# A change to a kernel

A Trainium2 kernel in raw Bass. Each change is traced through the code before it is run; then its result is given, and at the end why.

## The inputs

From the reference program:

~~~python
D_MODEL = 1024
BATCH = 1
SEQ = 1024
DEPTH = 1
DEC_BATCH = 8
DEC_SEQ = 4
PAST_LEN = 256
PAGE_SIZE = 128
H_M = 4
DH_M = 128
W_M = H_M * DH_M
CHUNK = 64
F_BIAS_LO = 3.0
F_BIAS_HI = 6.0
H_D = 4
DQK_D = 64
DV_D = 2 * DQK_D
W_D = H_D * DV_D
Q_BLOCK = 128
D_FF = 2816
CONV_W = 3
EPS = 1e-6
IN_SIZES = (W_M, W_M, W_M, W_M, 2 * H_M, H_D * 2 * DQK_D, H_D * 2 * DQK_D, W_D, D_MODEL, D_MODEL)
D_IN = 4 * W_M + 2 * H_M + 2 * H_D * 2 * DQK_D + W_D + 2 * D_MODEL
kernel_name = 'hybrid_mlstm_diffattn_convffn_step'
~~~

The reference program's inputs, by name, type and shape:

~~~text
x_prompt: float32 [1, 1024, 1024]
x_sample: float32 [8, 4, 1024]
c_prompt: float32 [1, 1024]
c_sample: float32 [8, 1024]
cache_k: float32 [1, 20, 128, 4, 128]
cache_v: float32 [1, 20, 128, 4, 128]
page_table: int32 [8, 2]
state_C: float32 [1, 8, 4, 128, 128]
state_n: float32 [1, 8, 4, 128]
state_m: float32 [1, 8, 4]
state_conv: float32 [1, 8, 2, 2816]
w_ada: float32 [1, 1024, 6144]
b_ada: float32 [1, 6144]
g_pre_mix: float32 [1, 1024]
g_post_mix: float32 [1, 1024]
w_in: float32 [1, 1024, 5640]
b_if: float32 [1, 8]
g_mlstm: float32 [1, 512]
lambda_q1: float32 [1, 64]
lambda_k1: float32 [1, 64]
lambda_q2: float32 [1, 64]
lambda_k2: float32 [1, 64]
g_diff: float32 [1, 512]
w_proj_m: float32 [1, 512, 1024]
w_proj_d: float32 [1, 512, 1024]
w_out: float32 [1, 1024, 1024]
g_pre_ffn: float32 [1, 1024]
g_post_ffn: float32 [1, 1024]
w_up: float32 [1, 1024, 5632]
conv_w: float32 [1, 3, 2816]
conv_b: float32 [1, 2816]
w_down: float32 [1, 2816, 1024]
~~~

## The kernel

This version passes the check below. Parts that the changes do not touch are left out, as marked.

~~~python
import math
from contextlib import ExitStack
import concourse.bass as bass
from concourse import mybir
from concourse.alu_op_type import AluOpType as ALU
ACT = mybir.ActivationFunctionType
F32 = mybir.dt.float32
F32R = mybir.dt.float32r
I32 = mybir.dt.int32
AX_X = mybir.AxisListType.X
P = 128
D_MODEL, SEQ, DEC_B, DEC_T, PAST, PAGE = 1024, 1024, 8, 4, 256, 128
H, DH, DQK, D_FF, CONV_W = 4, 128, 64, 2816, 3
W_MIX = H * DH
D_IN = 4 * W_MIX + 2 * H + 3 * W_MIX + 2 * D_MODEL
EPS = 1e-6
LAM_INIT = 0.8 - 0.6 * math.exp(0.0)
NEG = -1e30
TS = DEC_B * DEC_T
T = SEQ + TS
NTB, TB = 3, T // 3
KT = D_MODEL // P
NCH = SEQ // P
NTT = NCH + 1
FT = D_FF // P
NPG = PAST // PAGE
CW = 2048
NC_ = 256
ADA_CHUNKS = 6 * D_MODEL // NC_
TOK_C = TS + 1
Z_MQ, Z_MK, Z_MV, Z_DQ, Z_DK, Z_DV, Z_MO, Z_GM, Z_GD = 0, 4, 8, 12, 16, 20, 24, 28, 36
# ... lines 32 to 40 left out
def build(nc, ins, outs):
    I, O = ins, outs
# ... lines 43 to 45 left out
    def sb(name, shape, dt=F32):
        return cur[0].enter_context(nc.sbuf_tensor(name, shape, dt))
    def sem(name):
        return base.enter_context(nc.semaphore(name))
# ... lines 50 to 58 left out
    GATES = scratch("gate_scratch", (2, TOK_C, D_MODEL))
# ... lines 60 to 66 left out
    X1 = scratch("x1_scratch", (T, D_MODEL))
    ps = base.enter_context(nc.psum_tensor("ps", [P, 8, 512], F32))
    w_raw = sb("w_raw", [P, 2, CW])
    w_hi = sb("w_hi", [P, 2, CW], F32R)
    w_lo = sb("w_lo", [P, 2, CW], F32R)
    ident = sb("ident", [P, P])
# ... lines 73 to 75 left out
    ones = sb("ones", [P, P])
    ada_t = sb("ada_t", [P, 4, KT, TOK_C])
    gain_t = sb("gain_t", [P, 2 * H])
    ff_t = sb("ff_t", [P, FT, 20])
    neg_lam = sb("neg_lam", [P, 1])
    minus_half = sb("minus_half", [P, NTT])
    same_seq = sb("same_seq", [P, DEC_B])
# ... lines 83 to 88 stand in the diff
    w_loaded = [sem("w_loaded0"), sem("w_loaded1")]
    w_hi_ready = sem("w_hi_ready")
    w_lo_ready = sem("w_lo_ready")
    tile_done = sem("tile_done")
    class Steps:
        def __init__(self, name, names):
            self.sem, self.at = sem(name), {n: i + 1 for i, n in enumerate(names)}
            self.next = 1
            assert len(self.at) == len(names)
        def done(self, ins_, name):
            assert self.at[name] == self.next, name
# ... lines 100 to 103 left out
    def load_chunk(sp, slot, src, kt, split_before=None):
        if split_before is not None:
            sp.wait_ge(w_lo_ready, split_before)
        sp.dma_start(w_raw[:, slot, :].rearrange("p (k n) -> p k n", k=kt), src).then_inc(w_loaded[slot], 16)
    def split_hi(act, slot, loads, tiles_before=None):
        act.wait_ge(w_loaded[slot], loads)
        if tiles_before is not None:
            act.wait_ge(tile_done, tiles_before)
        act.activation(w_hi[:, slot, :], w_raw[:, slot, :], ACT.Copy).then_inc(w_hi_ready, 1)
    def split_lo(dve, slot, chunks):
        dve.wait_ge(w_hi_ready, chunks)
        dve.tensor_tensor(w_lo[:, slot, :], w_raw[:, slot, :], w_hi[:, slot, :].bitcast(F32),
                          ALU.subtract).then_inc(w_lo_ready, 1)
    def products(kt):
        return [(k, w, a) for k in range(kt) for w, a in ((0, 0), (0, 1), (1, 0))]
    def gemm_tile(pe, slot, kt, cols, j, a_hi, a_lo, bank, rows_ready=None, first=1):
        w = [x[:, slot, :].rearrange("p (k n) -> p k n", k=kt) for x in (w_hi, w_lo)]
        order = products(kt)
        for n, (k, wi, ai) in enumerate(order):
            if rows_ready is not None and n % 3 == 0:
                pe.wait_ge(rows_ready, k + first)
            for b in range(NTB):
                mm = pe.matmul(ps[:, bank + b, 0:TB], w[wi][:, k, j * P:(j + 1) * P],
                               (a_hi, a_lo)[ai][:, k, b * TB:(b + 1) * TB],
                               start=(n == 0), stop=(n == len(order) - 1))
        mm.then_inc(tile_done, 1)
    def loads_of(n):
        return 16 * (n // 2 + 1)
# ... lines 132 to 180 left out
    def tile_rows(t):
        return P if t < NCH else TS
    def kt2(ap):
        return ap.rearrange("p (b k) n -> p b k n", b=2)
    def of_tokens(which, t):
        A = ada_t[:, which]
        return A[:, :, TS:TS + 1].broadcast_to((P, KT, P)) if t < NCH else A[:, :, 0:TS]
    def transposed_banks(b, r):
        return ps[:, b:b + 2, :].rearrange("p b (k n) -> p b k n", k=4)[:, :, :, 0:r]
    with ExitStack() as scope:
# ... lines 191 to 193 left out
        NCOND = DEC_B + 1
# ... lines 195 to 197 left out
        def at(name, first, shape, dt=F32):
# ... lines 199 to 221 left out
        R = H * NCH
        assert NCH == DEC_B
        b_if = sb("b_if", [R, 2])
        WID = (P, DEC_T)
# ... lines 226 to 231 left out
        rows = [sb(f"rows{g}", [R, 5, w]) for g, w in enumerate(WID)]
# ... lines 233 to 236 left out
        BA, BT, BG_, A_END = 6, 7, NC_, 16
        def bank3(b):
            return ps[:, b:b + 3, 0:TB]
        order = [(p, q) for q in range(4) for p in (0, 1)]
# ... lines 241 to 760 left out
    with ExitStack() as scope:
# ... lines 762 to 767 left out
        stat = sb("stat", [P, 2, 8])
# ... lines 769 to 771 left out
        cols = sb("cols", [P, SEQ])
        row_in = sb("row_in", [H * NCH, 5, P])
        out_z = sb("out_z", [P, 2, TB])
        BS, BO, BT, BZ = 0, 4, 5, 7
# ... lines 776 to 821 left out
            def _(pool):
                retire(pool, early_sems)
                for h in range(H):
                    pool.wait_ge(a_ms, h + 1)
                    pool.tensor_tensor(ssq[:, h % 2, 1, :], ssq[:, h % 2, 0, :], minus_half[:, 0:NCH], ALU.pow).then_inc(o_rstd, 1)
# ... lines 827 to 1018 left out
    HALF_B = DEC_B // 2
# ... lines 1020 to 1051 left out
    NEWC = NPG * PAGE
    NK = NEWC + TS
# ... lines 1054 to 1067 left out
        order = products(KT)
        for n, (k, wi, ai) in enumerate(order):
# ... lines 1070 to 1085 left out
    with ExitStack() as scope:
# ... lines 1087 to 1094 left out
        C = big
# ... lines 1096 to 1104 left out
        at = sb("at", [P, NPG, H, DIAG])
# ... lines 1106 to 1171 left out
            def _(pool):
                pos.done(pool.memset(at[:], 0.0), "at0")
                pos.done(pool.memset(q_pad[:], 0.0), "q0")
                pos.done(pool.memset(mq_pad[:], 0.0), "mq0")
                dvs.wait(pool, "o_ms")
                pos.done(pool.tensor_tensor(o_s[:, 2:3], o_s[:, 1:2], minus_half[:, 0:1], ALU.pow), "pow_o")
                dvs.wait(pool, "ms")
                pos.done(pool.tensor_tensor(nq[:, 3:4], nq[:, 2:3], minus_half[:, 0:1], ALU.pow), "pow_h")
# ... lines 1180 to 1488 left out
    M_AT = nc.sbuf_base
    BRANCH_AT = M_AT + 4 * KT * T
# ... lines 1491 to 1494 left out
    with ExitStack() as scope:
        cur[0] = scope
        LS = 3
# ... lines 1498 to 1514 left out
        BK, BV, BS, BN, BC, BO, BG = 0, 1, 2, 3, 5, 1, 7
# ... lines 1516 to 1527 left out
        with nc.Block() as block:
# ... lines 1529 to 1581 left out
                    npo.done(pool.tensor_tensor(den[:, c % 2, 3, :], den[:, c % 2, 2, :], minus_half[:, 0:H], ALU.pow), ("pow", c))
# ... lines 1583 to 1633 left out
            def _(dve):
# ... lines 1635 to 1651 left out
                    ndv.done(dve.tensor_tensor(own, bank4(BO), own, ALU.mult), ("cols", c))
# ... lines 1653 to 1699 left out
            def _(pe):
                def prepare(c):
# ... lines 1702 to 1705 left out
                    for h in range(H):
                        tr = pe.transpose(ps[:, BK, h * P:(h + 1) * P], mk[:, s, h], ident[:])
# ... lines 1708 to 1712 left out
                    for h in range(H):
                        tr = pe.transpose(ps[:, BV, h * P:(h + 1) * P], mv[:, s, h], ident[:])
# ... lines 1715 to 1717 left out
                    for h in range(H):
                        mm = pe.matmul(ps[:, BS, h * P:(h + 1) * P], mk[:, s, h], mq[:, s, h], start=True, stop=True)
                    npe.done(mm, ("s", c))
                def out_tr(c):
# ... lines 1722 to 1725 left out
                    for h in range(H):
                        tr = pe.transpose(ps[:, BO, h * P:(h + 1) * P], mix[:, c % 2, h], ident[:])
# ... lines 1728 to 1736 left out
                for c in CH:
# ... lines 1738 to 1746 left out
                    for h in range(H):
                        mm = pe.matmul(pair(BN, h), w_t[:, s, h], v_1[:, s, h], start=True, stop=(c == 0))
                        if c:
                            mm = pe.matmul(pair(BN, h), i_bc[:, c % LS, h], c_st[:, s, h], start=False, stop=True)
# ... lines 1751 to 1754 left out
                    for h in range(H):
                        mm = pe.matmul(pair(BC, h), k_w[:, s, h], v_1[:, s, h], start=True, stop=True)
                    npe.done(mm, ("cu", c))
# ... lines 1758 to 1762 left out
                for h in range(H):
                    tr = pe.transpose(ps[:, BK, h * P:(h + 1) * P], c_st[:, NCH % 2, h, 0:DH], ident[:])
                npe.done(tr, "c_tr")
                until(GATE_TILES)
    gate_loaded = [sem("gate_m_loaded"), sem("gate_d_loaded")]
    gated = [sem("gated_m"), sem("gated_d")]
    samples_hi, samples_lo = sem("samples_hi"), sem("samples_lo")
# ... lines 1770 to 1779 stand in the diff
    def by_bank(ap):
# ... lines 1781 to 1792 stand in the diff
                def gate_load(k):
                    if k:
                        sp.wait_ge(merged_lo, k)
                    sp.dma_start(gate[0][:], ZT[Z_GM + k]).then_inc(gate_loaded[0], 16)
                    if k:
                        sp.wait_ge(merged_sum, k)
                    sp.dma_start(gate[1][:], ZT[Z_GD + k]).then_inc(gate_loaded[1], 16)
                for h in range(2, H):
                    sp.dma_start(branch[:, H + h], BRANCH[h]).then_inc(n_br[h % 2], 16)
                gate_load(0)
# ... lines 1803 to 1808 stand in the diff
                        load_chunk(sp, 0, w_cols(I["w_out"][0], 0), KT, OUT0 - 1)
                    if k == 5:
# ... lines 1811 to 1819 stand in the diff
                for k in range(KT):
                    if k == H:
                        split_hi(act, 1, loads_of(PROJ0 + 1), TILE4)
                    if k >= H + 2:
                        act.wait_ge(n_br[k % 2], 32)
                    act.activation(acts_hi[:, k, 0:SEQ], branch[:, k], ACT.Copy).then_inc(samples_hi, 1)
                for k in range(KT):
                    if k in (3, 7):
                        n = PROJ0 + 2 if k == 3 else OUT0
                        split_hi(act, 0, loads_of(n), TILE4 + 2 * k + 1)
# ... lines 1830 to 1840 stand in the diff
                dve.tensor_tensor(acts_lo[:, :, SEQ:T], branch_s[:], acts_hi[:, :, SEQ:T].bitcast(F32), ALU.subtract)\
                    .then_inc(samples_lo, 1)
                for k in range(KT):
                    if k == H:
                        split_lo(dve, 1, PROJ0 + 2)
                    dve.wait_ge(samples_hi, k + 2)
                    dve.tensor_tensor(acts_lo[:, k, 0:SEQ], branch[:, k], acts_hi[:, k, 0:SEQ].bitcast(F32), ALU.subtract)\
                        .then_inc(samples_lo, 1)
                for k in range(KT):
                    for g in range(2):
                        dve.wait_ge(gate_loaded[g], 16 * (k + 1))
                        dve.wait_ge(tile_done, TILE4 + 2 * k + g + 1)
                        dve.tensor_tensor(by_bank(gate[g][:]), by_bank(gate[g][:]), banks(3 * g), ALU.mult)\
                            .then_inc(gated[g], 1)
                        if g == 0 and k in (3, 7):
                            split_lo(dve, 0, PROJ0 + (3 if k == 3 else 5))
                    dve.wait_ge(gated[0], k + 1)
                    dve.wait_ge(gated[1], k + 1)
                    dve.tensor_tensor(gate[0][:], gate[0][:], gate[1][:], ALU.add).then_inc(merged_sum, 1)
                    if k in (3, 7):
                        split_lo(dve, 1, PROJ0 + (4 if k == 3 else 6))
# ... lines 1862 to 1872 stand in the diff
                    for g in range(2):
                        pe.wait_ge(w_lo_ready, PROJ0 + 2 * (k // 4) + g + 1)
                        if k:
# ... lines 1876 to 1889 stand in the diff
        xr_loaded = [sem(f"xr_loaded_{nm}{s}") for s in range(2)]
        yr_tp = sem(f"yr_tp_{nm}")
        yr_ss = sem(f"yr_ss_{nm}")
        yr_v = sem(f"yr_v_{nm}")
        yr_rstd = sem(f"yr_rstd_{nm}")
        yr_g = sem(f"yr_g_{nm}")
        yr_x = sem(f"yr_x_{nm}")
        yr_stored = [sem(f"yr_stored_{nm}{s}") for s in range(2)]
        if i == 0:
            h_ss, h_v, h_rstd = sem("h_ss"), sem("h_v"), sem("h_rstd")
            h_s, h_tp, h_m = sem("h_scaled"), sem("h_tp"), sem("h_mul")
            h_aff, h_hi, h_lo = sem("h_shifted"), sem("h_hi"), sem("h_lo")
        else:
            lv_tp, lv_rows = sem("lv_tp"), sem("lv_rows")
        with ExitStack() as scope:
            cur[0] = scope
            gain = sb(f"gain_{nm}", [P, 2, D_MODEL])
            xr = sb(f"xr_{nm}", [P, 2, D_MODEL])
            YS = 4
            yr = sb(f"yr_{nm}", [P, YS, D_MODEL])
            sqr = sb(f"sqr_{nm}", [P, D_MODEL], mybir.dt.bfloat16)
            stats = sb(f"stats_{nm}", [P, NTT, 6])
            if i == 0:
                hs = sb("hs", [P, 2, D_MODEL])
                h_a = sb("h_a", [P, 2, KT, P])
# ... lines 1915 to 1917 left out
            def halves(b, r):
                return ps[0:r, b:b + 2, :]
            def rows2(ap, r):
                return ap[0:r].rearrange("p (b n) -> p b n", b=2)
            with nc.Block() as block:
                @block.sync
                def _(sp):
# ... lines 1925 to 1942 left out
                def _(pe):
                    def y_rows(t):
# ... lines 1945 to 1949 left out
                        for k in range(KT):
                            tr = pe.transpose(ps[0:r, b + k // 4, k % 4 * P:(k % 4 + 1) * P],
                                              y_t[:, k, t * P:t * P + r], ident[:])
                        tr.then_inc(yr_tp, 1)
                    def h_cols(t):
                        r, b = tile_rows(t), 4 + 2 * (t % 2)
                        pe.wait_ge(h_s, t + 1)
                        if t >= 2:
                            pe.wait_ge(h_m, t - 1)
                        for k in range(KT):
                            tr = pe.transpose(ps[:, b + k // 4, k % 4 * P:k % 4 * P + r],
                                              hs[0:r, t % 2, k * P:(k + 1) * P], ident[0:r, 0:r])
                        tr.then_inc(h_tp, 1)
                    if i == 1:
                        for g in range(2):
                            if g:
                                pe.wait_ge(lv_rows, 1)
                            for f in range(16 * g, min(16 * g + 16, FT)):
                                tr = pe.transpose(ps[0:18, 4 + f % 16 // 4, f % 4 * P:(f % 4 + 1) * P], last_vals[:, f, :], ident[:])
# ... lines 1969 to 1980 left out
                def _(act):
                    def y_square(t):
                        r = tile_rows(t)
                        act.wait_ge(yr_tp, t + 1)
                        if t:
                            act.wait_ge(yr_ss, t)
                        if i == 0 and t >= 3:
                            act.wait_ge(h_ss, t - 2)
                        act.activation(rows2(sqr[:], r), halves(2 * (t % NB), r), ACT.Square,
                                       accum_out=stats[0:r, t, 0:1]).then_inc(yr_ss, 1)
                    def h_square(t):
                        r = tile_rows(t)
                        act.wait_ge(yr_x, t + 1)
                        act.wait_ge(yr_ss, min(t + 3, NTT))
                        if t + 2 >= NTT:
                            act.wait_ge(h_ss, t)
                        act.activation(sqr[0:r], yr[0:r, t % YS, :], ACT.Square, accum_out=stats[0:r, t, 3:4]).then_inc(h_ss, 1)
                    def h_scale(t):
                        r = tile_rows(t)
                        act.wait_ge(h_rstd, t + 1)
                        if t >= 2:
                            act.wait_ge(h_tp, t - 1)
                        act.activation(hs[0:r, t % 2, :], yr[0:r, t % YS, :], ACT.Copy, scale=stats[0:r, t, 5:6]).then_inc(h_s, 1)
                    def h_up(t):
                        r = tile_rows(t)
                        act.wait_ge(h_aff, t + 1)
                        act.activation(acts_hi[:, :, t * P:t * P + r], h_a[:, t % 2, :, 0:r], ACT.Copy).then_inc(h_hi, 1)
# ... lines 2008 to 2026 left out
                def _(dve):
                    dve.wait_ge(gain_loaded, 32)
                    def y_stat(t):
                        r = tile_rows(t)
                        dve.wait_ge(yr_ss, t + 1)
                        dve.tensor_scalar(stats[0:r, t, 1:2], stats[0:r, t, 0:1], 1.0 / D_MODEL, EPS, ALU.mult, ALU.add).then_inc(yr_v, 1)
                    def y_out(t):
                        r, s = tile_rows(t), t % 2
                        yt = yr[:, t % YS, :]
                        dve.wait_ge(yr_rstd, t + 1)
                        if t >= YS:
                            dve.wait_ge(yr_stored[s], 16 * (t // 2))
                            if i == 0:
                                dve.wait_ge(h_s, t - YS + 1)
                        dve.scalar_tensor_tensor(out=rows2(yt, r), in0=halves(2 * (t % NB), r), scalar=stats[0:r, t, 2:3],
                                                 in1=rows2(gain[:, t // NCH, :], r), op0=ALU.mult, op1=ALU.mult).then_inc(yr_g, 1)
                        dve.wait_ge(xr_loaded[s], 16 * (t // 2 + 1))
                        dve.wait_ge(yr_g, t + 1)
                        dve.tensor_tensor(yt[0:r], yt[0:r], xr[0:r, s, :], ALU.add).then_inc(yr_x, 1)
                    def h_stat(t):
                        r = tile_rows(t)
                        dve.wait_ge(h_ss, t + 1)
                        dve.tensor_scalar(stats[0:r, t, 4:5], stats[0:r, t, 3:4], 1.0 / D_MODEL, EPS, ALU.mult, ALU.add).then_inc(h_v, 1)
                    def h_mul(t):
                        r = tile_rows(t)
                        dve.wait_ge(h_tp, t + 1)
                        if t >= 2:
                            dve.wait_ge(h_lo, t - 1)
                        dve.tensor_tensor(kt2(h_a[:, t % 2, :, 0:r]), transposed_banks(4 + 2 * (t % 2), r),
                                          kt2(of_tokens(2, t)), ALU.mult).then_inc(h_m, 1)
                    def h_low(t):
                        r = tile_rows(t)
                        dve.wait_ge(h_hi, t + 1)
                        dve.tensor_tensor(acts_lo[:, :, t * P:t * P + r], h_a[:, t % 2, :, 0:r],
                                          acts_hi[:, :, t * P:t * P + r].bitcast(F32), ALU.subtract).then_inc(h_lo, 1)
# ... lines 2062 to 2073 left out
                def _(pool):
                    def h_shift(t):
                        r = tile_rows(t)
                        pool.wait_ge(h_m, t + 1)
                        pool.tensor_tensor(h_a[:, t % 2, :, 0:r], h_a[:, t % 2, :, 0:r], of_tokens(3, t), ALU.add).then_inc(h_aff, 1)
                    for t in range(NTT + 4 if i == 0 else NTT):
                        if t < NTT:
                            r = tile_rows(t)
                            pool.wait_ge(yr_v, t + 1)
                            pool.tensor_tensor(stats[0:r, t, 2:3], stats[0:r, t, 1:2], minus_half[0:r, 0:1], ALU.pow).then_inc(yr_rstd, 1)
                        if i == 0 and 0 <= t - 2 < NTT:
                            r = tile_rows(t - 2)
                            pool.wait_ge(h_v, t - 1)
# ... lines 2087 to 2099 stand in the diff
    a_kept = sem("a_kept")
    f_conv = sem("f_conv")
    f_gelu = sem("f_gelu")
    f_mul = sem("f_mul")
    g_hi_s, g_lo_s = sem("g_hi"), sem("g_lo")
    f_add = sem("f_add")
    TAIL = CONV_W - 1
# ... lines 2107 to 2120 stand in the diff
            def parts(buf, b):
                return [(buf[:, TAIL:TAIL + 2 * TB].rearrange("p (b t) -> p b t", b=2), ps[:, b:b + 2, 0:TB]),
                        (buf[:, TAIL + 2 * TB:TAIL + SEQ], ps[:, b + 2, 0:EDGE]),
                        (seqs(buf)[:, :, TAIL:], ps[:, b + 2, EDGE:TB].rearrange("p (b t) -> p b t", b=DEC_B))]
            def tiles_at(i):
                return TILE6 + 4 + 12 * (i - 1)
            with nc.Block() as block:
                @block.sync
                def _(sp):
                    def down(i):
                        return I["w_down"][0].rearrange("(k p) n -> p k n", p=P)[:, bass.ds(2 * i, 2), :]
                    with sp.Fori(0, 2 * (NPAIR // 2) - 1, 2) as m:
                        for q in range(2):
                            i = m + 1 + q
                            n = FFN0 + 3 * m + 3 * q + 2
                            load_chunk(sp, q % 2, up_chunk(i, 0), KT, n - 1)
                            load_chunk(sp, (q + 1) % 2, down(i - 1), 2, n)
                            load_chunk(sp, q % 2, up_chunk(i, 1), KT, n + 1)
                    load_chunk(sp, 0, down(NPAIR - 1), 2, FFN0 + 3 * NPAIR - 2)
                @block.gpsimd
                def _(pool):
                    for j in range(2):
                        pool.memset(a_ext[j][:, 0:TAIL], 0.0).then_inc(a_state, 1)
                    for k in range(KT):
                        pool.memset(f_t[:, k, :], 0.0).then_inc(f_add, 1)
                    def pair(i, first):
# ... lines 2147 to 2154 left out
                        for j in range(2):
                            n = 2 * i + j
                            pool.wait_ge(a_evac, 3 * n + 3)
                            keep = last_vals[:, bass.ds(2 * i + j, 1), :].rearrange("p f n -> p (f n)")
                            pool.tensor_copy(keep[:, 0:TAIL], a_ext[j][:, SEQ:SEQ + TAIL]).then_inc(a_kept, 1)
                            pool.tensor_copy(keep[:, TAIL:].rearrange("p (b w) -> p b w", b=DEC_B),
                                             seqs(a_ext[j])[:, :, DEC_T:DEC_T + TAIL]).then_inc(a_kept, 1)
# ... lines 2162 to 2168 left out
                def _(act):
                    def a_tile(i, j, tile, first):
                        act.wait_ge(tile_done, tile)
# ... lines 2172 to 2174 left out
                        for dst, src in parts(a_ext[j], 3 * j):
                            act.activation(dst, src, ACT.Copy).then_inc(a_evac, 1)
                    def gelu(i, j):
                        act.wait_ge(f_conv, 3 * (2 * i + j) + 3)
                        act.activation(conv[j][:, TAIL:AX], conv[j][:, TAIL:AX], ACT.Gelu_apprx_tanh).then_inc(f_gelu, 1)
                    def g_up(i, j, tiles):
                        act.wait_ge(f_mul, 3 * (2 * i + j) + 3)
                        if tiles is not None:
                            act.wait_ge(tile_done, tiles)
                        act.activation(g_hi[:, j, 0:SEQ], conv[j][:, TAIL:TAIL + SEQ], ACT.Copy).then_inc(g_hi_s, 1)
# ... lines 2185 to 2191 stand in the diff
                    gelu(0, 1)
                    g_up(0, 0, None)
                    g_up(0, 1, None)
                    def pair(i, q, loads):
                        t0 = tiles_at(i)
                        split_hi(act, (q + 1) % 2, loads[0], t0)
# ... lines 2198 to 2200 left out
                        split_hi(act, q % 2, loads[1], t0 + 2)
                        gelu(i, 1)
                        split_hi(act, (q + 1) % 2, loads[2], t0 + 10)
# ... lines 2204 to 2210 left out
                def _(dve):
                    def conv_op(i, j, w, first=False):
                        n = 2 * i + j
                        if w == 0:
                            dve.wait_ge(a_evac, 3 * n + 3)
# ... lines 2216 to 2229 left out
                    def mul_b(i, j, tile):
                        dve.wait_ge(tile_done, tile)
# ... lines 2232 to 2234 left out
                    def g_low(i, j):
                        n = 2 * i + j
                        dve.wait_ge(g_hi_s, 2 * n + 1)
                        dve.tensor_tensor(g_lo[:, j, 0:SEQ], conv[j][:, TAIL:TAIL + SEQ], g_hi[:, j, 0:SEQ].bitcast(F32),
                                          ALU.subtract).then_inc(g_lo_s, 1)
                        dve.wait_ge(g_hi_s, 2 * n + 2)
                        dve.tensor_tensor(g_lo[:, j, SEQ:T].rearrange("p (b t) -> p b t", b=DEC_B), seqs(conv[j])[:, :, TAIL:],
                                          g_hi[:, j, SEQ:T].rearrange("p (b t) -> p b t", b=DEC_B).bitcast(F32),
                                          ALU.subtract).then_inc(g_lo_s, 1)
                    def add_down(k, tile, adds):
                        dve.wait_ge(tile_done, tile)
# ... lines 2246 to 2252 stand in the diff
                        conv_op(0, 1, w, True)
                    split_lo(dve, 0, FFN0 + 3)
                    for j in range(2):
                        mul_b(0, j, TILE6 + 3 + j)
                    for j in range(2):
                        g_low(0, j)
                    dve.wait_ge(f_add, KT)
                    def pair(i, q, n):
                        t0 = tiles_at(i)
                        split_lo(dve, (q + 1) % 2, n)
# ... lines 2263 to 2274 left out
                    with dve.Fori(0, 2 * (NPAIR // 2) - 1, 2) as m:
                        for q in range(2):
                            pair(m + 1 + q, q, FFN0 + 3 * m + 3 * q + 4)
# ... lines 2278 to 2280 left out
                def _(pe):
                    def down(i, slot, left, counts):
                        pe.wait_ge(g_lo_s, 4 * i + 4)
                        for k in range(KT):
                            if k < 2:
                                pe.wait_ge(left, counts[k])
                            else:
                                pe.wait_ge(f_add, KT * (i + 1) + k - 1)
                            gemm_tile(pe, slot, 2, D_MODEL, k, g_hi, g_lo, 3 * (k % 2))
                    def pair(i, q, n):
# ... lines 2291 to 2309 stand in the diff
                    pe.wait_ge(w_lo_ready, FFN0 + 3 * NPAIR)
                    down(NPAIR - 1, 0, f_mul, (6 * NPAIR - 3, 6 * NPAIR))
        post_norm(1, f_t, x1_rows, y_out_rows, last_vals)
    base.close()
_OUTS = [
    ("y_prompt", (1, SEQ, D_MODEL)), ("y_sample", (DEC_B, DEC_T, D_MODEL)),
# ... lines 2316 to 2322 left out
def kernel(**inputs):
# ... lines 2324 to 2329 left out
    for name, a in inputs.items():
        a = _np.ascontiguousarray(a)
        arrays[f"in_{name}"] = a
        ins[name] = nc.dram_tensor(f"in_{name}", a.shape, _mybir.dt.from_np(a.dtype), kind="ExternalInput").ap()
    for name, shape in _OUTS:
        outs[name] = nc.dram_tensor(f"out_{name}", shape, F32, kind="ExternalOutput").ap()
# ... lines 2336 to 2338 left out
~~~

## The check

Each version is built for the chip and then run in the instruction-level simulator with its race detector on. The run must end, and the outputs must be finite and agree with the reference within bounds. A version can fail by a data race, a semaphore race, a deadlock, NaN or inf, wrong values, a read of memory that it has not written, or a refusal by the build. The simulator fills memory that was never written with NaN and refuses most reads of bytes that still belong to an earlier tile.

## Change 1, to the kernel above

~~~diff
--- before.py
+++ after.py
@@ -83,6 +83,7 @@
     rows_t = sb("rows_t", [P, 5, H * NCH])
     decay_p = sb("decay_p", [P, H * NCH])
     branch_s = sb("branch_s", [P, KT, TS])
+    acts_hi_at = nc.sbuf_base
     acts_hi = sb("acts_hi", [P, KT, T], F32R)
     acts_lo_at = nc.sbuf_base
     acts_lo = sb("acts_lo", [P, KT, T], F32R)
@@ -1770,10 +1771,11 @@
     merged_sum = sem("merged_sum")
     merged_hi = sem("merged_hi")
     merged_lo = sem("merged_lo")
-    y_evac = [sem("y_evac_act"), sem("y_evac_dve")]
     OUT0, TILE5 = PROJ0 + 4, TILE4 + 2 * KT
     OUT_CHUNKS = D_MODEL // NC_
-    FFN0, TILE6 = OUT0 + OUT_CHUNKS, TILE5 + KT
+    HALF_OF = {(0, 0): 1, (1, 0): 2, (0, 1): 3, (1, 1): 4}
+    HALF_OF.update({(t, hf): 2 * t + hf + 1 for t in range(2, NTT) for hf in range(2)})
+    FFN0, TILE6 = OUT0 + OUT_CHUNKS, TILE5 + 2 * NTT
     WP = CW // 4
     def banks(b):
         return ps[:, b:b + NTB, 0:TB]
@@ -1781,12 +1783,47 @@
         return ap.rearrange("p (b t) -> p b t", b=NTB)
     def up_chunk(i, half):
         return w_cols(I["w_up"][0], half * D_FF + NC_ * i)
-    y_t = nc.alloc_sbuf_tensor_at("y_t", [P, KT, T], F32, offset=acts_lo_at)
+    def x_rows(t):
+        return I["x_prompt"][0, t * P:(t + 1) * P, :] if t < NCH else I["x_sample"].rearrange("b t d -> (b t) d")
+    def x1_rows(t):
+        return X1[t * P:t * P + tile_rows(t), :]
+    mg_hi = nc.alloc_sbuf_tensor_at("mg_hi", [P, KT, T], F32R, offset=M_AT)
+    mg_lo = nc.alloc_sbuf_tensor_at("mg_lo", [P, KT, T], F32R, offset=BRANCH_AT)
+    YS = 3
+    xw_hi = nc.alloc_sbuf_tensor_at("w_out_hi", [P, 2, CW], F32R, offset=acts_hi_at)
+    xw_lo = nc.alloc_sbuf_tensor_at("w_out_lo", [P, 2, CW], F32R, offset=acts_hi_at + 8 * CW)
+    yr = nc.alloc_sbuf_tensor_at("yr_mix", [P, YS, D_MODEL], F32, offset=acts_lo_at)
+    xr = nc.alloc_sbuf_tensor_at("xr_mix", [P, 2, D_MODEL], F32, offset=acts_lo_at + 4 * YS * D_MODEL)
+    hs = nc.alloc_sbuf_tensor_at("hs", [P, 2, D_MODEL], F32, offset=acts_lo_at + 4 * (YS + 2) * D_MODEL)
+    sqr = nc.alloc_sbuf_tensor_at("sqr_mix", [P, D_MODEL], mybir.dt.bfloat16, offset=acts_lo_at + 4 * (YS + 4) * D_MODEL)
+    gain_loaded = sem("gain_loaded")
+    xr_loaded = [sem("xr_loaded0"), sem("xr_loaded1")]
+    yr_ss, yr_v, yr_rstd = sem("yr_ss"), sem("yr_v"), sem("yr_rstd")
+    yr_g, yr_x = sem("yr_g"), sem("yr_x")
+    yr_stored = [sem(f"yr_stored{s}") for s in range(YS)]
+    h_ss, h_v, h_rstd = sem("h_ss"), sem("h_v"), sem("h_rstd")
+    h_s, h_tp, h_m = sem("h_scaled"), sem("h_tp"), sem("h_mul")
+    h_aff, h_hi, h_lo = sem("h_shifted"), sem("h_hi"), sem("h_lo")
+    def first_token(t):
+        return t * P if t < NCH else T - P
+    def token_rows(t):
+        return slice(0, P) if t < NCH else slice(P - TS, P)
+    def cols_of(t):
+        return slice(t * P, t * P + tile_rows(t))
     with ExitStack() as scope:
         cur[0] = scope
-        mg_hi = sb("mg_hi", [P, KT, T], F32R)
-        mg_lo = sb("mg_lo", [P, KT, T], F32R)
+        sb("merged_home", [P, 2 * KT * T])
+        h_a = nc.alloc_sbuf_tensor_at("h_a", [P, 2, KT, P], F32, offset=nc.sbuf_base)
         gate = [sb("gate_m", [P, T]), sb("gate_d", [P, T])]
+        gain = sb("gain_mix", [P, 2, D_MODEL])
+        stats = sb("stats_mix", [P, NTT, 6])
+        BH = 6
+        def y_banks(t):
+            return ps[token_rows(t), 2 * (t % 3):2 * (t % 3) + 2, :]
+        def halves(ap):
+            return ap.rearrange("p (b n) -> p b n", b=2)
+        def stat(t, i):
+            return stats[token_rows(t), t, i:i + 1]
         with nc.Block() as block:
             @block.sync
             def _(sp):
@@ -1803,6 +1840,8 @@
                 for g in range(2):
                     src = (I["w_proj_m"][0], I["w_proj_d"][0])[g].rearrange("(k p) n -> p k n", p=P)
                     load_chunk(sp, g, src[:, :, WP:2 * WP], W_MIX // P, PROJ0 + g + 1)
+                sp.dma_start(gain[:, 0, :], GATES[0, TS:TS + 1, :].broadcast_to((P, D_MODEL))).then_inc(gain_loaded, 16)
+                sp.dma_start(gain[P - TS:P, 1, :], GATES[0, 0:TS, :]).then_inc(gain_loaded, 16)
                 for k in range(1, KT):
                     gate_load(k)
                     if k == 4:
@@ -1811,9 +1850,39 @@
                         load_chunk(sp, 1, w_cols(I["w_out"][0], NC_), KT, OUT0)
                 for c in range(2, OUT_CHUNKS):
                     load_chunk(sp, c % 2, w_cols(I["w_out"][0], c * NC_), KT, OUT0 + c - 1)
+                def x_load(t):
+                    sp.dma_start(xr[token_rows(t), t % 2, :], x_rows(t)).then_inc(xr_loaded[t % 2], 16)
+                sp.wait_ge(tile_done, TILE5)
+                x_load(0)
+                x_load(1)
                 for half in range(2):
                     load_chunk(sp, half, up_chunk(0, half), KT, FFN0 - 1 + half)
+                for t in range(NTT):
+                    sp.wait_ge(yr_x, t + 1)
+                    sp.dma_start(x1_rows(t), yr[token_rows(t), t % YS, :]).then_inc(yr_stored[t % YS], 16)
+                    if t + 2 < NTT:
+                        x_load(t + 2)
                 sp.wait_ge(n_st, 16 * (H + 1))
+                for s in range(YS):
+                    sp.wait_ge(yr_stored[s], 16 * (NTT // YS))
+            @block.gpsimd
+            def _(pool):
+                def h_shift(t):
+                    r = tile_rows(t)
+                    pool.wait_ge(h_m, t + 1)
+                    pool.tensor_tensor(h_a[:, t % 2, :, 0:r], h_a[:, t % 2, :, 0:r], of_tokens(3, t), ALU.add).then_inc(h_aff, 1)
+                for t in range(NTT):
+                    half = minus_half[token_rows(t), 0:1]
+                    pool.wait_ge(yr_v, t + 1)
+                    pool.tensor_tensor(stat(t, 2), stat(t, 1), half, ALU.pow).then_inc(yr_rstd, 1)
+                    pool.wait_ge(yr_rstd, t + 1)
+                    if t:
+                        h_shift(t - 1)
+                        pool.wait_ge(h_aff, t)
+                    pool.wait_ge(h_v, t + 1)
+                    pool.tensor_tensor(stat(t, 5), stat(t, 4), half, ALU.pow).then_inc(h_rstd, 1)
+                    pool.wait_ge(h_rstd, t + 1)
+                h_shift(NTT - 1)
             @block.scalar
             def _(act):
                 act.activation(acts_hi[:, :, SEQ:T], branch_s[:], ACT.Copy).then_inc(samples_hi, 1)
@@ -1830,11 +1899,36 @@
                         split_hi(act, 1, loads_of(n + 1), TILE4 + 2 * k + 2)
                     act.wait_ge(merged_sum, k + 1)
                     act.activation(mg_hi[:, k, :], gate[0][:], ACT.Copy).then_inc(merged_hi, 1)
-                for c in range(OUT_CHUNKS):
-                    if c:
-                        split_hi(act, (c + 1) % 2, loads_of(OUT0 + c + 1), TILE5 + 2 * c)
-                    act.wait_ge(tile_done, TILE5 + 2 * c + 1)
-                    act.activation(by_bank(y_t[:, 2 * c, :]), banks(0), ACT.Copy).then_inc(y_evac[0], 1)
+                for c in range(2, OUT_CHUNKS):
+                    act.wait_ge(w_loaded[c % 2], loads_of(OUT0 + c))
+                    act.activation(xw_hi[:, c - 2, :], w_raw[:, c % 2, :], ACT.Copy).then_inc(w_hi_ready, 1)
+                def y_square(t):
+                    act.wait_ge(tile_done, TILE5 + HALF_OF[t, 1])
+                    if t:
+                        act.wait_ge(h_ss, t)
+                    act.activation(halves(sqr[token_rows(t)]), y_banks(t), ACT.Square, accum_out=stat(t, 0)).then_inc(yr_ss, 1)
+                def h_square(t):
+                    act.wait_ge(yr_x, t + 1)
+                    act.wait_ge(yr_ss, t + 1)
+                    act.activation(sqr[token_rows(t)], yr[token_rows(t), t % YS, :], ACT.Square, accum_out=stat(t, 3)).then_inc(h_ss, 1)
+                def h_scale(t):
+                    act.wait_ge(h_rstd, t + 1)
+                    if t >= 2:
+                        act.wait_ge(h_tp, t - 1)
+                    act.activation(hs[token_rows(t), t % 2, :], yr[token_rows(t), t % YS, :], ACT.Copy, scale=stat(t, 5)).then_inc(h_s, 1)
+                def h_up(t):
+                    act.wait_ge(h_aff, t + 1)
+                    act.activation(mg_hi[:, :, cols_of(t)], h_a[:, t % 2, :, 0:tile_rows(t)], ACT.Copy).then_inc(h_hi, 1)
+                for t in range(NTT):
+                    if t == NTT - 1:
+                        split_hi(act, 0, loads_of(FFN0), TILE5 + HALF_OF[t, 0])
+                    y_square(t)
+                    h_square(t)
+                    if t:
+                        h_up(t - 1)
+                    h_scale(t)
+                h_up(NTT - 1)
+                split_hi(act, 1, loads_of(FFN0 + 1))
             @block.vector
             def _(dve):
                 dve.wait_ge(samples_hi, 1)
@@ -1862,11 +1956,52 @@
                     dve.wait_ge(merged_hi, k + 1)
                     dve.tensor_tensor(mg_lo[:, k, :], gate[0][:], mg_hi[:, k, :].bitcast(F32), ALU.subtract)\
                         .then_inc(merged_lo, 1)
-                for c in range(OUT_CHUNKS):
-                    if c:
-                        split_lo(dve, (c + 1) % 2, OUT0 + c + 2)
-                    dve.wait_ge(tile_done, TILE5 + 2 * c + 2)
-                    dve.tensor_copy(by_bank(y_t[:, 2 * c + 1, :]), banks(3)).then_inc(y_evac[1], 1)
+                for c in range(2, OUT_CHUNKS):
+                    dve.wait_ge(w_hi_ready, OUT0 + c + 1)
+                    dve.tensor_tensor(xw_lo[:, c - 2, :], w_raw[:, c % 2, :], xw_hi[:, c - 2, :].bitcast(F32), ALU.subtract)\
+                        .then_inc(w_lo_ready, 1)
+                dve.wait_ge(gain_loaded, 32)
+                def y_stat(t):
+                    dve.wait_ge(yr_ss, t + 1)
+                    dve.tensor_scalar(stat(t, 1), stat(t, 0), 1.0 / D_MODEL, EPS, ALU.mult, ALU.add).then_inc(yr_v, 1)
+                def y_out(t):
+                    r = token_rows(t)
+                    y = yr[r, t % YS, :]
+                    dve.wait_ge(yr_rstd, t + 1)
+                    if t >= YS:
+                        dve.wait_ge(yr_stored[t % YS], 16 * (t // YS))
+                        dve.wait_ge(h_s, t - YS + 1)
+                    dve.scalar_tensor_tensor(out=halves(y), in0=y_banks(t), scalar=stat(t, 2), in1=halves(gain[r, t // NCH, :]),
+                                             op0=ALU.mult, op1=ALU.mult).then_inc(yr_g, 1)
+                    dve.wait_ge(xr_loaded[t % 2], 16 * (t // 2 + 1))
+                    dve.wait_ge(yr_g, t + 1)
+                    dve.tensor_tensor(y, y, xr[r, t % 2, :], ALU.add).then_inc(yr_x, 1)
+                def h_stat(t):
+                    dve.wait_ge(h_ss, t + 1)
+                    dve.tensor_scalar(stat(t, 4), stat(t, 3), 1.0 / D_MODEL, EPS, ALU.mult, ALU.add).then_inc(h_v, 1)
+                def h_mul(t):
+                    r = tile_rows(t)
+                    dve.wait_ge(h_tp, t + 1)
+                    if t >= 2:
+                        dve.wait_ge(h_lo, t - 1)
+                    dve.tensor_tensor(kt2(h_a[:, t % 2, :, 0:r]), transposed_banks(BH, r), kt2(of_tokens(2, t)), ALU.mult).then_inc(h_m, 1)
+                def h_low(t):
+                    dve.wait_ge(h_hi, t + 1)
+                    dve.tensor_tensor(mg_lo[:, :, cols_of(t)], h_a[:, t % 2, :, 0:tile_rows(t)], mg_hi[:, :, cols_of(t)].bitcast(F32),
+                                      ALU.subtract).then_inc(h_lo, 1)
+                for t in range(NTT):
+                    if t == NTT - 1:
+                        split_lo(dve, 0, FFN0 + 1)
+                    y_stat(t)
+                    if t:
+                        h_mul(t - 1)
+                    y_out(t)
+                    h_stat(t)
+                    if t:
+                        h_low(t - 1)
+                h_mul(NTT - 1)
+                h_low(NTT - 1)
+                split_lo(dve, 1, FFN0 + 2)
             @block.tensor
             def _(pe):
                 for k in range(KT):
@@ -1876,14 +2011,69 @@
                             pe.wait_ge(gated[g], k)
                         gemm_tile(pe, g, W_MIX // P, WP, k % 4, acts_hi[:, 4 * g:4 * g + 4, :],
                                   acts_lo[:, 4 * g:4 * g + 4, :], 3 * g, samples_lo if k == 0 else None, 2 + 4 * g)
-                for c in range(OUT_CHUNKS):
-                    pe.wait_ge(w_lo_ready, OUT0 + c + 1)
-                    for j in range(2):
-                        if c:
-                            pe.wait_ge(y_evac[j], c)
-                        else:
-                            pe.wait_ge(gated[j], KT)
-                        gemm_tile(pe, c % 2, KT, NC_, j, mg_hi, mg_lo, 3 * j, merged_lo if c == 0 and j == 0 else None)
+                def y_part(t, bank, cols, whi, wlo, ks):
+                    c0 = first_token(t)
+                    for k in ks:
+                        for n, (wi, ai) in enumerate(((0, 0), (1, 0), (0, 1))):
+                            w = (whi, wlo)[wi].rearrange("p s (k n) -> p s k n", k=KT)[:, :, k, :]
+                            mm = pe.matmul(ps[:, bank, cols].rearrange("p (s n) -> p s n", n=NC_), (mg_hi, mg_lo)[ai][:, k, c0:c0 + P], w,
+                                           start=(k == 0 and n == 0), stop=(k == KT - 1 and n == 2), skip_group_check=True)
+                    return mm
+                def chunk_part(t, c, ks):
+                    return y_part(t, 2 * t, slice(c * NC_, (c + 1) * NC_), w_hi[:, c:c + 1, :], w_lo[:, c:c + 1, :], ks)
+                def half_tile(t, hf):
+                    w = ((w_hi, w_lo), (xw_hi, xw_lo))[hf]
+                    y_part(t, 2 * (t % 3) + hf, slice(0, 2 * NC_), w[0][:], w[1][:], range(KT)).then_inc(tile_done, 1)
+                pe.wait_ge(w_lo_ready, OUT0 + 1)
+                pe.wait_ge(gated[0], KT)
+                pe.wait_ge(merged_lo, KT - 1)
+                for t in range(2):
+                    chunk_part(t, 0, range(KT - 1))
+                pe.wait_ge(merged_lo, KT)
+                for t in range(2):
+                    chunk_part(t, 0, (KT - 1,))
+                pe.wait_ge(w_lo_ready, OUT0 + 2)
+                for t in range(2):
+                    chunk_part(t, 1, range(KT)).then_inc(tile_done, 1)
+                pe.wait_ge(w_lo_ready, OUT0 + 4)
+                pe.wait_ge(gated[1], KT)
+                for t in range(2):
+                    half_tile(t, 1)
+                def h_cols(t):
+                    r, rows = tile_rows(t), token_rows(t)
+                    pe.wait_ge(h_s, t + 1)
+                    if t:
+                        pe.wait_ge(h_m, t)
+                    for k in range(KT):
+                        tr = pe.transpose(ps[:, BH + k // 4, k % 4 * P:k % 4 * P + r], hs[rows, t % 2, k * P:(k + 1) * P], ident[rows, rows])
+                    tr.then_inc(h_tp, 1)
+                for t in range(2, NTT):
+                    if t >= 3:
+                        pe.wait_ge(yr_g, t - 2)
+                    half_tile(t, 0)
+                    half_tile(t, 1)
+                    if t == 2:
+                        h_cols(0)
+                    h_cols(t - 1)
+                def up_part(j, b):
+                    w = [x[:, 0, :].rearrange("p (k n) -> p k n", k=KT) for x in (w_hi, w_lo)]
+                    order = products(KT)
+                    for n, (k, wi, ai) in enumerate(order):
+                        mm = pe.matmul(ps[:, 3 * j + b, 0:TB], w[wi][:, k, j * P:(j + 1) * P], (mg_hi, mg_lo)[ai][:, k, b * TB:(b + 1) * TB],
+                                       start=(n == 0), stop=(n == len(order) - 1))
+                    return mm
+                pe.wait_ge(w_lo_ready, FFN0 + 1)
+                pe.wait_ge(yr_g, NTT - 2)
+                pe.wait_ge(h_lo, 6)
+                up_part(0, 0)
+                up_part(0, 1)
+                h_cols(NTT - 1)
+                pe.wait_ge(yr_g, NTT)
+                up_part(1, 0)
+                up_part(1, 1)
+                pe.wait_ge(h_lo, NTT)
+                for j in range(2):
+                    up_part(j, 2).then_inc(tile_done, 1)
     def post_norm(i, y_t, x_src, dst, last_vals=None):
         nm = ("mix", "ffn")[i]
         gain_loaded = sem(f"gain_loaded_{nm}")
@@ -2087,13 +2277,8 @@
                             pool.tensor_tensor(stats[0:r, t - 2, 5:6], stats[0:r, t - 2, 4:5], minus_half[0:r, 0:1], ALU.pow).then_inc(h_rstd, 1)
                         if i == 0 and 0 <= t - 4 < NTT:
                             h_shift(t - 4)
-    def x_rows(t):
-        return I["x_prompt"][0, t * P:(t + 1) * P, :] if t < NCH else I["x_sample"].rearrange("b t d -> (b t) d")
-    def x1_rows(t):
-        return X1[t * P:t * P + tile_rows(t), :]
     def y_out_rows(t):
         return O["y_prompt"][0, t * P:(t + 1) * P, :] if t < NCH else O["y_sample"].rearrange("b t d -> (b t) d")
-    post_norm(0, y_t, x_rows, x1_rows)
     NPAIR = FT // 2
     a_evac = sem("a_evac")
     a_state = sem("a_state")
@@ -2107,14 +2292,21 @@
     AX = TAIL + SEQ + DEC_B * (TAIL + DEC_T)
     with ExitStack() as outer:
         cur[0] = outer
-        f_t = sb("f_t", [P, KT, T])
-        last_vals = sb("last_vals", [P, FT, TAIL * (1 + DEC_B)])
+        low = [acts_hi_at]
+        def below(name, shape, dt=F32):
+            t = nc.alloc_sbuf_tensor_at(name, shape, dt, offset=low[0])
+            low[0] += (4 * math.prod(shape[1:]) + 31) // 32 * 32
+            assert low[0] <= M_AT
+            return t
+        f_t = below("f_t", [P, KT, T])
+        last_vals = below("last_vals", [P, FT, TAIL * (1 + DEC_B)])
         with ExitStack() as scope:
             cur[0] = scope
-            a_ext = [sb(f"a_ext{j}", [P, AX]) for j in range(2)]
+            sb("h2_home", [P, 2 * KT * T])
+            g_hi = below("g_hi_t", [P, 2, T], F32R)
+            g_lo = below("g_lo_t", [P, 2, T], F32R)
+            a_ext = [below("a_ext0", [P, AX]), sb("a_ext1", [P, AX])]
             conv = [sb(f"conv{j}", [P, AX]) for j in range(2)]
-            g_hi = sb("g_hi_t", [P, 2, T], F32R)
-            g_lo = sb("g_lo_t", [P, 2, T], F32R)
             def seqs(ap):
                 return ap[:, TAIL + SEQ:AX].rearrange("p (b w) -> p b w", b=DEC_B)
             EDGE = SEQ - 2 * TB
@@ -2185,7 +2377,6 @@
                         act.activation(g_hi[:, j, SEQ:T].rearrange("p (b t) -> p b t", b=DEC_B), seqs(conv[j])[:, :, TAIL:],
                                        ACT.Copy).then_inc(g_hi_s, 1)
                     a_tile(0, 0, TILE6 + 1, True)
-                    split_hi(act, 1, loads_of(FFN0 + 1), TILE6)
                     gelu(0, 0)
                     a_tile(0, 1, TILE6 + 2, True)
                     split_hi(act, 0, loads_of(FFN0 + 2), TILE6 + 2)
@@ -2246,7 +2437,6 @@
                         dve.wait_ge(f_add, adds)
                         dve.tensor_tensor(by_bank(f_t[:, k, :]), by_bank(f_t[:, k, :]), banks(3 * (k % 2)), ALU.add)\
                             .then_inc(f_add, 1)
-                    split_lo(dve, 1, FFN0 + 2)
                     for w in range(CONV_W):
                         conv_op(0, 0, w, True)
                     for w in range(CONV_W):
@@ -2291,19 +2481,17 @@
                         pe.wait_ge(w_lo_ready, n + 1)
                         for j in range(2):
                             pe.wait_ge(f_mul, 6 * i - 3 + 3 * j)
-                            gemm_tile(pe, q % 2, KT, NC_, j, acts_hi, acts_lo, 3 * j)
+                            gemm_tile(pe, q % 2, KT, NC_, j, mg_hi, mg_lo, 3 * j)
                         pe.wait_ge(w_lo_ready, n + 2)
                         down(i - 1, (q + 1) % 2, a_evac, (6 * i + 3, 6 * i + 6))
                         pe.wait_ge(w_lo_ready, n + 3)
                         for j in range(2):
                             pe.wait_ge(f_add, KT * (i + 1) - 1 + j)
-                            gemm_tile(pe, q % 2, KT, NC_, j, acts_hi, acts_lo, 3 * j)
-                    for h in range(2):
-                        pe.wait_ge(w_lo_ready, FFN0 + h + 1)
-                        for j in range(2):
-                            if h:
-                                pe.wait_ge(a_evac, 3 * j + 3)
-                            gemm_tile(pe, h, KT, NC_, j, acts_hi, acts_lo, 3 * j)
+                            gemm_tile(pe, q % 2, KT, NC_, j, mg_hi, mg_lo, 3 * j)
+                    pe.wait_ge(w_lo_ready, FFN0 + 2)
+                    for j in range(2):
+                        pe.wait_ge(a_evac, 3 * j + 3)
+                        gemm_tile(pe, 1, KT, NC_, j, mg_hi, mg_lo, 3 * j)
                     with pe.Fori(0, 2 * (NPAIR // 2) - 1, 2) as m:
                         for q in range(2):
                             pair(m + 1 + q, q, FFN0 + 3 * m + 3 * q + 2)
~~~

### Trace

1. Hunks in order.
- a. `acts_hi_at` records the address of `acts_hi`.
- b. `y_evac` goes; `HALF_OF` is added; `TILE6 = TILE5 + 2 * NTT`.
- c. `y_t` goes. `mg_hi` sits at `M_AT`, `mg_lo` at `BRANCH_AT`, `xw_hi`/`xw_lo` over `acts_hi`, `yr`, `xr`, `hs`, `sqr` over `acts_lo`, `h_a` over the gates. New `gain`, `stats`, semaphores, `BH = 6`.
- d. SP loads `gain` and `xr`, stores X1; a new pool program.
- e. ACT and DVE split w_out chunks 2, 3 into `xw_*` and run the norm.
- f. PE: token-major w_out GEMM, `h_cols`, `up_part`.
- g. `post_norm(0, ...)` goes.
- h. FFN buffers move through `below`; the splits of chunk FFN0+1 move up; FFN GEMMs read `mg_*`.

2. Counts. KT=8, NTT=9, T=1056, TB=352. PE adds to `tile_done` after TILE5: chunk_part(0,1)=1, (1,1)=2, half_tile(0,1)=3, (1,1)=4, then t=2: 5, 6, up to t=8: 17, 18. This matches `HALF_OF` and TILE6 = TILE5+18. `up_part(j, 2)` gives TILE6+1, +2, as `a_tile` expects.

3. Does `mg_lo` overwrite `branch`? The allocation of `branch` is left out; the name `BRANCH_AT` suggests the same bytes. DVE reads all `branch[:, k]` before the first `mg_lo` write, which waits `merged_hi`. That follows `merged_sum`, `gated`, `tile_done`, and a PE tile that waited `samples_lo` only in part (`k + first`, up to 2+4g+3). For g=1 that is 9, all of the increments, and `merged_sum` waits `gated[1]`. ACT's reads precede via `samples_hi`. Ordered.

4. `xw_hi` over `acts_hi`. ACT waits only `w_loaded`, but earlier waited `merged_sum >= 8`, which follows `tile_done >= TILE4+16 = TILE5`; every PE read of `acts_*` is complete. `xw_lo` covers bytes 16384 to 32768 of `acts_hi` (33792 long) and waits `w_hi_ready >= OUT0+c+1`. The reads of `acts_hi` by DVE ended before `samples_lo` reached 9. SP's `x_load` waits `tile_done >= TILE5`. `sqr` ends at 4·7·1024+2048 = 30720, inside `acts_lo`.

5. `w_hi_ready` and `w_lo_ready`. Chunks OUT0, OUT0+1 are split at k=7; `xw` splits give OUT0+3, OUT0+4 = FFN0. SP loads up chunk 0 into slot 0 after `w_lo_ready >= FFN0-1`, slot 1 after FFN0; both raw slots have been read by then. Each semaphore has one producing engine.

6. PSUM accumulation. chunk_part(0,0) opens bank 0, chunk_part(1,0) bank 2. Both finish k=7 before chunk 1 starts with `start=True` in columns 256:512 of the same banks. The Trainium skill, PSUM page, says that flag clears bits over the bank and leaves data, so columns 0:256 keep their sums. Bank 2 is free after `gated[0] >= 8`; bank 3 after `gated[1] >= 8`, waited before half_tile(1,1).

7. Bank reuse. t=3 writes banks 0,1 after `yr_g >= 1`; `y_out(0)` followed `yr_rstd`, `yr_v`, `yr_ss`, so ACT's read also ended. t=8 uses banks 4,5 after `yr_g >= 6`. ACT and DVE reads of one tile are ordered by that chain. `up_part(0,0/1)` takes banks 0,1 after `yr_g >= 7` (t=6). `up_part(1,·)` takes 3,4 after `yr_g >= 9`, which also frees 2 and 5. Banks 6,7: `h_cols(t)` waits `h_m >= t`.

8. In-place `mg_hi`. `h_up(t)` writes columns of tile t, after `h_tp >= t+1`. The skill's TensorE page says matmuls complete in program order, and `h_cols(t)` follows half_tile(t). Tile 8 reads columns 928:1056, overlapping tile 7's 896:1024. `h_cols(7)` is issued in trip t=8 after both halves, so `h_up(7)` and `h_low(7)` come later. `up_part` b=0,1 reads columns 0:704, tiles 0 to 5: `h_lo >= 6`. b=2 waits `h_lo >= 9`.

9. `h_a` over the gates. 8192 bytes over 8448. First write `h_mul(0)` follows `h_tp`, hence PE's wait `merged_lo >= 8`, the last read of `gate[0]`; `gate[1]` was last read for `merged_sum`. Slot reuse waits `h_lo >= t-1`, which follows `h_hi`.

10. Deadlock? ACT: y_sq(t), h_sq(t), h_up(t-1), h_scale(t). DVE: y_stat(t), h_mul(t-1), y_out(t), h_stat(t), h_low(t-1).
- Trip 0 runs to `h_scale(0)`. `h_mul(0)` needs `h_cols(0)`, issued after half_tile(2,·), which has no wait. Then `y_out(1)`, `h_shift(0)`, `h_up(0)`, `h_scale(1)`, `h_cols(1)`.
- Trip t=3 needs `yr_g >= 1`, long met.
- t=8: ACT `split_hi` waits TILE5+17, issued after `h_cols(6)`, which needs `h_scale(6)`, earlier on ACT. That is the last read of `w_hi` slot 0. DVE `split_lo(0, FFN0+1)` needs only ACT past `h_scale(7)`, which needs `h_stat(7)`, earlier on DVE.
- `h_cols(8)` needs `h_scale(8)`, needing `y_out(8)`, `h_mul(7)`, `h_cols(7)`; all earlier. No cycle.
- `split_hi(act, 1, ...)` has no tile wait; ACT already waited TILE5+18 in `y_square(8)`, past the last read of slot 1.

11. DMA semaphores. `yr_stored[s]`: store t+3 follows `yr_x >= t+4`, after DVE waited `16*(t//3)`; totals 48 each, as SP waits. `xr_loaded`: `x_load(t+2)` follows `yr_x >= t+1`, after DVE's wait of the previous count. `gain_loaded` is waited at its full 32. `sqr` rewrites wait `h_ss >= t` and `yr_ss >= t+1`.

12. Tile 8, partitions 96:128. `y_banks`, `stat`, `gain[96:128, 1]`, `xr`, `yr`, `minus_half` all start at 96, so the SBUF inputs share a quadrant. `gain[96:128,1,:]` is loaded from `GATES[0, 0:TS]`. The transpose takes `hs[96:128]` and `ident[96:128, 96:128]`, writing the first 32 columns of each 128-column block of banks 6 and 7. The TensorE page allows tile positions 0/32/64/96 matching the operands' start, and also marks quadrant 3 of the column XBUS table as not supported; this is a row position. `h_cols(8)` is a 32-row tile writing banks 6,7 after `h_m >= 8`, separate from banks 0,1 of the preceding `up_part`. Whether the builder accepts base 96 is not printed.

13. Operands. `y_part` uses fp32r `mg` as a 128×128 stationary operand and a moving operand of up to 2×256 = 512 columns, one bank. `xw_*` and `mg_*` are written as F32R. `skip_group_check=True` is new in the printed lines; its builder is not printed.

14. Space and FFN. `below`: `f_t` 33792, `last_vals` 22·18·4 = 1584→1600, `g_hi` and `g_lo` 8448 each, `a_ext0` AX=1074, 4296→4320; sum 56608, inside the 67584 of `acts_hi`+`acts_lo`, below `M_AT`. `merged_home` and `h2_home` reserve 67584 from the scope base. The merge scope grows by 8192+216 bytes for `gain`, `stats`; the total cannot be formed. `f_t` and the first `TAIL` columns of `a_ext0` are memset by pool in the new block; the X1 stores from `yr` were waited by SP in the previous block. Banks 0 to 5 cross the block edge and are read after `tile_done >= TILE6+1/2`. `h2_home` is allocated over live `mg_*`, which are read under the names that wrote them.

15. Weighing. No missing wait, cycle or count error appears in the printed lines. The riskiest new access is the overwrite of `mg_hi` tile 7 against tile 8's read of columns 928:1024, closed by `h_cols(t - 1)` standing after `half_tile(t, 1)` and `dve.wait_ge(h_tp, t + 1)`. Residual risks are a refusal of the partition-96 transpose or of space, and stale-tile reads through aliases. The forecast is a pass.

Verdict before the run: it passes the check (chance of passing: 60 in 100).

### Result

The version passed the check. It also gave the right result on a Trainium2 chip.

## Why change 1 passed

A near version failed with a data race:

~~~text
RaceCondition: Serialization hazard (Pool instruction with Q7 core 0 reading SBUF partitions 96-111 then Pool instruction with Q7 core 6 reading SBUF partitions 96-111): the earlier instruction is Pool instruction #136 and engine Pool is only synchronized with Pool instructions through #135 when the current instruction issues; two Q7 cores both reading, or both writing, the same 16 SBUF partitions at the same time can corrupt data and hang the Pool engine (seen on trn2 hardware). Make the Pool engine wait for the earlier instruction's completion before it issues the current one.
Earlier instruction:
[cut]
~~~

From that version to this one:

~~~diff
--- before.py
+++ after.py
@@ -1876,8 +1876,11 @@
                     pool.wait_ge(yr_v, t + 1)
                     pool.tensor_tensor(stat(t, 2), stat(t, 1), half, ALU.pow).then_inc(yr_rstd, 1)
+                    pool.wait_ge(yr_rstd, t + 1)
                     if t:
                         h_shift(t - 1)
+                        pool.wait_ge(h_aff, t)
                     pool.wait_ge(h_v, t + 1)
                     pool.tensor_tensor(stat(t, 5), stat(t, 4), half, ALU.pow).then_inc(h_rstd, 1)
+                    pool.wait_ge(h_rstd, t + 1)
                 h_shift(NTT - 1)
             @block.scalar
~~~

The fragile place is the new pool program at t = 8, where `token_rows(t)` is `slice(P - TS, P)`, partitions 96 to 127. Both `ALU.pow` instructions then start at partition 96. Q7 cores count from the operand's start partition, so core 0 serves 96-111. `h_shift` uses `h_a[:, t % 2, :, 0:r]` from partition 0, where core 6 serves 96-111.

The message names this shape: core 0 reading 96-111, then core 6 reading them. The message is cut before it names the instructions, but the pow into `stat(8, 2)` followed by `h_shift(7)` is the only pair of this shape that the near version leaves unordered. The rule comes from the message: two cores both reading, or both writing, the same 16 partitions need a wait for the earlier instruction's completion, even on different tensors. The Trainium skill, GPSIMD Engine Reference, states that consecutive Pool instructions are no barrier between cores, and asks for a wait where one reads partitions that a different core wrote in the preceding one; it does not state this rule for two reads or two writes. The hazard is real on trn2.

`pool.wait_ge(yr_rstd, t + 1)` closes that pair. `pool.wait_ge(h_aff, t)` closes the reverse order, `h_shift(7)` then the pow into `stat(8, 5)`. `pool.wait_ge(h_rstd, t + 1)` guards the same shape before `h_shift(NTT - 1)`, a pair already ordered through `h_m >= 9`, `h_tp >= 9`, `h_s >= 9` and `h_rstd >= 9`; dropping either wait alone is not run. The near version's `h_m` wait follows `h_mul(7)`, which VectorE issues before it waits on `yr_rstd >= 9`, so it orders nothing here. In `post_norm` all these operands start at partition 0, so the core map never shifts.

The trace in hindsight. The trace reached the pass without examining the risk that the near version shows. No step checks neighbouring Pool instructions; step 12 saw the partition-96 start only for input quadrants and the transpose, and step 15 ranked another access riskiest. Steps 2 and 7 to 11 carried the forecast; their counts hold, apart from one index in step 11.

Step 11 misstates one count: before store t+3, VectorE waits for `yr_stored` to reach 16·((t+3)//3), not 16·(t//3); its conclusion stands. The sizes of step 14 hold: 1584→1600, 4296→4320, sum 56608.

Steps 3, 12, 13 and 14 rested on left-out lines. The result settles base 96, `skip_group_check`, space and the aliases.

To carry over. When a change gives a Pool compute instruction a start partition other than 0 beside one that starts at 0, check that between them Pool has a wait that covers the earlier instruction's completion, or an explicit drain, in both orders, even where they touch different tensors.
